# A change to a kernel

A Trainium2 kernel in raw Bass. Each change is traced through the code before it is run; then its result is given, and at the end why.

## The inputs

From the reference program:

~~~python
D_MODEL = 1024
BATCH = 1
SEQ = 512
DEPTH = 2
HEAD_DIM = 64
Q_BLOCK = 128
EPS = 1e-6
NEG_INF = -1e30
A_HEADS = 8
A_PATTERNS = ((128, 1), (512, 4), (2048, 16))
B_HEADS = 4
B_DK = 64
B_DV = 128
B_GATE_RANK = 16
B_GATE_TAU = 16.0
B_CHUNK = 64
C_HEADS = 8
C_KV_HEADS = 2
C_WINDOW = 128
D_HEADS = 8
D_Q_RANK = 384
D_KV_RANK = 256
D_NOPE = 64
D_ROPE = 32
D_V = 64
ROPE_BASE = 10000.0
D_FF = -(-8 * D_MODEL // (3 * 256)) * 256
L0_IN_SIZES = (A_HEADS * HEAD_DIM, A_HEADS * HEAD_DIM, A_HEADS * HEAD_DIM,
               B_HEADS * B_DK, B_HEADS * B_DK, B_HEADS * B_DV, B_HEADS * B_DV, B_GATE_RANK)
L0_IN = sum(L0_IN_SIZES)
L0_MIX = A_HEADS * HEAD_DIM + B_HEADS * B_DV
L1_IN_SIZES = (C_HEADS * HEAD_DIM, C_KV_HEADS * HEAD_DIM, C_KV_HEADS * HEAD_DIM,
               D_Q_RANK, D_KV_RANK, D_ROPE)
L1_IN = sum(L1_IN_SIZES)
L1_MIX = C_HEADS * HEAD_DIM + D_HEADS * D_V
N_EVEN = (DEPTH + 1) // 2
N_ODD = DEPTH // 2
GRID_W = 64
CTX_LEN = 256
N_MIXERS = 2
def setup_inputs(seed=0):
    out = dict(first_inputs(seed))
    for name, value in second_inputs(seed + 1).items():
        if name != "x":
            out[name + "_2"] = value
    return out
def setup_inputs(seed=0):
    import zlib
    import numpy as np
    out = dict(_drawn_inputs(seed))
    spreads = {}
    factors = {'norm_ffn_post': 3.097,
     'gla_norm': 3.304,
     'mla_q_norm': 8.0,
     'mla_kv_norm': 7.469,
     'ctx_2': 2.899,
     'c_ctx_2': 3.631,
     'norm1_g_2': 2.757,
     'norm2_g_2': 3.103,
     'ga_b_in_2': 8.0,
     'ga_ln_g_2': 8.0,
     'ga_ln_b_2': 8.0,
     'ga_b_s_2': 5.233,
     'ga_b_out_2': 8.0,
     'rw_w1_2': 8.0,
     'rw_w2_2': 8.0,
     'rw_a0_2': 3.274,
     'rw_a1_2': 6.447,
     'rw_a2_2': 6.36,
     'rw_k_k_2': 172.128,
     'rw_k_a_2': 2.945,
     'rw_ln_g_2': 6.78,
     'rw_ln_b_2': 62.059,
     'moe_b_grp_2': 8.0,
     'moe_b_exp_2': 8.0,
     'swa_sinks': 24.155}
    for name, (base, spread) in spreads.items():
        noise = np.random.default_rng([zlib.crc32(name.encode()), seed]).standard_normal(out[name].shape)
        drawn = base * np.exp(spread * noise) if base else spread * noise
        out[name] = jnp.asarray(drawn.astype(out[name].dtype))
    for name, factor in factors.items():
        out[name] = (out[name] * factor).astype(out[name].dtype)
    return out
~~~

## The kernel

This version passes the check below. Parts that the changes do not touch are left out, as marked.

~~~python
import math
from contextlib import ExitStack
import numpy as np
import concourse.bass as bass
from concourse import mybir
F32 = mybir.dt.float32
F32R = mybir.dt.float32r
I32 = mybir.dt.int32
ACT = mybir.ActivationFunctionType
ALU = mybir.AluOpType
AX = mybir.AxisListType
P = 128
D = 1024
# ... lines 14 to 21 left out
class Stage:
    zeroed = []
# ... lines 24 to 29 left out
    def sb(self, name, shape, dt=F32):
        return self.stack.enter_context(self.nc.sbuf_tensor(f"{self.name}_{name}", shape, dt))
    def ps(self, name, shape, dt=F32):
        return self.stack.enter_context(self.nc.psum_tensor(f"{self.name}_{name}", shape, dt))
    def sem(self, name):
        s = self.nc.alloc_semaphore(f"{self.name}_{name}")
        self.sems.append(s)
        return s
    def block(self):
        return self.nc.Block()
    def __exit__(self, *exc):
        self.stack.close()
        if exc[0] is None:
            for s in Stage.zeroed:
# ... lines 44 to 46 left out
            Stage.zeroed = self.sems
def twice(x):
    return x.rearrange("p (o n) -> p o n", o=1).broadcast_to([x.shape[0], 2, x.shape[1]])
class Chain:
    def __init__(self, eng, sem, base=0):
        self.eng, self.sem, self.base, self.n = eng, sem, base, 0
# ... lines 53 to 62 left out
def project(nc, name, hT, n_tok, jobs, const=None, parts=None, mix=None):
    with Stage(nc, name) as st:
# ... lines 65 to 76 left out
        stored, mixed = st.sem("stored"), st.sem("mixed")
# ... lines 78 to 99 left out
        with st.block() as block:
            @block.sync
            def _(sp):
                def store(c):
# ... lines 104 to 107 left out
                    for dst, src in jobs[c].get("stores", ()):
                        sp.dma_start(dst, src).then_inc(stored, 16)
# ... lines 110 to 129 left out
                if n_stores:
                    sp.wait_ge(stored, 16 * n_stores)
# ... lines 132 to 179 left out
def project_split(nc, name, hT, n_tok, jobs, const=None, parts=None, mix=None):
    RAW = 4
    with Stage(nc, name) as st:
# ... lines 183 to 192 left out
        stored, mixed = st.sem("stored"), st.sem("mixed")
# ... lines 194 to 216 left out
        with st.block() as block:
            @block.sync
            def _(sp):
                def store(c):
# ... lines 221 to 224 left out
                    for dst, src in jobs[c].get("stores", ()):
                        sp.dma_start(dst, src).then_inc(stored, 16)
# ... lines 227 to 234 left out
                if n_stores:
                    sp.wait_ge(stored, 16 * n_stores)
# ... lines 237 to 304 left out
def copy_to(dest, columns=None):
    def epi(which, engine, chain, j, n0, ps):
        ps = ps[:, 0:columns or ps.shape[1]]
        if which == "act":
            return engine.activation(dest(j, n0), ps, ACT.Copy)
        return engine.tensor_copy(dest(j, n0), ps)
    return epi
def norm_transpose(nc, name, S, tiles, hT, cols=None, rows=None, h_dram=None, scaled=True, lo=None):
    T = len(tiles)
# ... lines 314 to 316 left out
    with Stage(nc, name) as st:
# ... lines 318 to 327 left out
        stored = [st.sem("stored0"), st.sem("stored1")]
# ... lines 329 to 352 left out
        with st.block() as block:
# ... lines 354 to 365 left out
            def _(dve):
# ... lines 367 to 370 left out
                def make(t):
                    if t >= 2:
                        dve.wait_ge(turned, (t - 1) * halves)
                        if h_dram is not None:
                            dve.wait_ge(stored[t % 2], 16 * (t // 2))
# ... lines 376 to 411 left out
            if h_dram is not None:
                @block.sync
                def _(sp):
                    for t in range(T):
                        sp.wait_ge(xn_ready, t + 1)
                        sp.dma_start(h_dram[t * P:(t + 1) * P, :], xn[t % 2][:]).then_inc(stored[t % 2], 16)
                    for u in range(min(2, T)):
                        sp.wait_ge(stored[u], 16 * ((T - u + 1) // 2))
def residual_norm(nc, name, S, y, x_tiles, gain_row):
    T = len(x_tiles)
# ... lines 422 to 462 left out
def attention(nc, name, S, qT, kT, v, out, heads, dh, scale, back, group=1, slope0=None, rel=None, extra=None,
              causal=None, sinks=None):
    W = 4 * P
    with Stage(nc, name) as st:
# ... lines 467 to 474 left out
        logits = [st.sb(f"logits{b}", [P, W]) for b in range(2)]
# ... lines 476 to 490 left out
        stored = [st.sem(f"stored{u}") for u in range(2)]
# ... lines 492 to 497 left out
        with st.block() as block:
            @block.sync
            def _(sp):
# ... lines 501 to 505 left out
                def load(h, u):
                    hk = h // group if group > 1 else h
                    sp.dma_start(q[u][:], qT[bass.ds(h, 1), :, :].rearrange("a d t -> (a d) t")).then_inc(head_loaded[u], 16)
                    sp.dma_start(k[u][:], kT[bass.ds(hk, 1), :, :].rearrange("a d t -> (a d) t")).then_inc(head_loaded[u], 16)
                    sp.dma_start(vv[u][:], v.rearrange("(t p) c -> p t c", p=P)[:, :, bass.ds(hk * HD, HD)]).then_inc(head_loaded[u], 16)
                    if sinks is not None:
                        sp.dma_start(sink[u][:], sinks[bass.ds(h, 1)].partition_broadcast(P)).then_inc(head_loaded[u], 16)
                def store(h, u):
                    sp.wait_ge(out_scaled, h * NT + NT + AHEAD)
                    sp.dma_start(out.rearrange("(t p) c -> p t c", p=P)[:, :, bass.ds(h * HD, HD)], o[u][:]).then_inc(stored[u], 16)
                load(0, 0)
                load(1, 1)
                with sp.Fori(0, heads // 2 - 1) as i:
                    for u in range(2):
                        store(2 * i + u, u)
                        sp.wait_ge(stored[u], 16 * i + 16)
                        load(2 * i + 2 + u, u)
                for u in range(2):
                    store(heads - 2 + u, u)
                    sp.wait_ge(stored[u], 16 * (heads // 2))
            @block.tensor
            def _(pe):
                pe.sem_inc(scores_ready, AHEAD)
                pe.sem_inc(turned, AHEAD)
                pe.sem_inc(out_ready, AHEAD)
# ... lines 531 to 563 left out
            def _(act):
                act.sem_inc(probs_ready, AHEAD)
                with act.Fori(0, heads // 2) as i:
                    for u in range(2):
                        for b in range(NT):
# ... lines 569 to 574 left out
                            act.activation(probs[b % 2][:, 0:w], logits[b % 2][:, 0:w], ACT.Exp, bias=negtop[b % 2][:],
                                           accum_out=den[b % 2][:]).then_inc(probs_ready, 1)
            @block.vector
            def _(dve):
                dve.sem_inc(max_ready, AHEAD)
                dve.sem_inc(turned_copied, AHEAD)
                dve.sem_inc(out_scaled, AHEAD)
# ... lines 582 to 588 left out
                def biggest(n, u, b, steps):
# ... lines 590 to 592 left out
                    dve.sem_inc(unit_begun, 1)
                    steps.step(nc.vector.tensor_tensor_reduce(out=logits[b % 2][:, 0:w], in0=ps_s[b % 2][:, 0:w], in1=bias[u][:, W - w:W],
# ... lines 595 to 632 left out
def attention_tables():
# ... lines 634 to 638 left out
    return {
# ... lines 640 to 642 left out
        "zero_extra": np.zeros((P, 4 * P), f),
# ... lines 644 to 646 left out
def gla_decay(nc, name, S, z, log_a):
    width = z.shape[1] * z.shape[2]
    with Stage(nc, name) as st:
        t1, t2 = st.sb("t1", [P, width]), st.sb("t2", [P, width])
        act_step, dve_step, stored = st.sem("act_step"), st.sem("dve_step"), st.sem("stored")
        zf = z[:].rearrange("p t c -> p (t c)")
        with st.block() as block:
# ... lines 654 to 666 left out
            def _(sp):
                sp.wait_ge(dve_step, 2)
                sp.dma_start(log_a.rearrange("(t p) c -> p t c", p=P), t1[:].rearrange("p (t c) -> p t c", t=NT)).then_inc(stored, 16)
                sp.wait_ge(stored, 16)
def gla(nc, name, S, qT, kT, v, r, log_a, tri, norm_row, out, col0):
    NC = SEQ // B_CHUNK
    with Stage(nc, name) as st:
# ... lines 674 to 689 left out
        const_loaded, loaded, stored = st.sem("const_loaded"), [st.sem(f"loaded{u}") for u in range(2)], st.sem("stored")
# ... lines 691 to 696 left out
        with st.block() as block:
            @block.sync
            def _(sp):
                sp.dma_start(trit[:], tri).then_inc(const_loaded, 16)
                sp.dma_start(normt[:], norm_row.partition_broadcast(P)).then_inc(const_loaded, 16)
                def load(h, u):
                    for dst, src in ((qs, qT), (ks, kT)):
                        sp.dma_start(dst[u][:], src[bass.ds(h, 1), :, :].rearrange("a d t -> (a d) t")).then_inc(loaded[u], 16)
                    for dst, src, w in ((vts, v, B_DV), (rts, r, B_DV), (las, log_a, B_DK)):
                        sp.dma_start(dst[u][:], src.rearrange("(t p) c -> p t c", p=P)[:, :, bass.ds(h * w, w)]).then_inc(loaded[u], 16)
                load(0, 0)
                load(1, 1)
                sp.sem_inc(o_free, 1)
                def finish(h, u):
                    sp.wait_ge(dve_step, h * V + V)
                    sp.sem_inc(inputs_free, 1)
                    sp.dma_start(out.rearrange("(t p) c -> p t c", p=P)[:, :, bass.ds(h * B_DV + col0, B_DV)], o[:]).then_inc(stored, 16)
                def release(h):
                    sp.wait_ge(stored, 16 * h + 16)
                    sp.sem_inc(o_free, 1)
# ... lines 717 to 725 left out
            def _(pe):
                pe.wait_ge(const_loaded, 32)
                with pe.Fori(0, B_HEADS // 2) as i:
                    for u in range(2):
# ... lines 730 to 742 left out
                        pe.sem_inc(pe_passed, 1)
# ... lines 744 to 778 left out
            def _(dve):
                dve.wait_ge(const_loaded, 32)
                with dve.Fori(0, B_HEADS // 2) as i:
                    for u in range(2):
# ... lines 783 to 788 left out
                        steps.mark(nc.vector.tensor_tensor(chunks(mid), c3, c3[:, :, B_CHUNK // 2 - 1:B_CHUNK // 2].broadcast_to([B_DK, NC, B_CHUNK]), ALU.subtract))
                        steps.step(nc.vector.tensor_tensor(chunks(last), c3[:, :, B_CHUNK - 1:B_CHUNK].broadcast_to([B_DK, NC, B_CHUNK]), c3, ALU.subtract))
# ... lines 791 to 795 left out
                        steps.mark(nc.vector.tensor_tensor(att[:], p_att[:], trit[:].rearrange("s (a c) -> s a c", a=1).broadcast_to([P, NT, P]), ALU.mult))
# ... lines 797 to 818 left out
def swiglu_up(nc, name, h_hi, h_lo, w_gate_up, guT, cond, ada_w, ada, spare):
    AC = ada_w.shape[1] // (FT + 2)
    assert AC * (FT + 2) == ada_w.shape[1]
    with Stage(nc, name) as st:
# ... lines 823 to 835 left out
        with st.block() as block:
            @block.sync
            def _(sp):
                def load(s):
                    sp.dma_start(w[:], w_gate_up[bass.ds(s, 1)].rearrange("a p g k f -> (a p) g k f")).then_inc(loaded, 16)
                def load_ada(c, u):
                    sp.dma_start(ada_buf[u], ada_w[:, bass.ds(c * AC, AC)].rearrange("(k p) n -> p k n", p=P)).then_inc(ada_loaded[u], 16)
# ... lines 843 to 857 left out
            def _(pe):
                pe.sem_inc(up_ready, AHEAD)
# ... lines 860 to 897 left out
            def _(dve):
                dve.sem_inc(multiplied, AHEAD)
                def ada_terms(c, u, k0):
                    dve.wait_ge(ada_loaded[u], 16 * k0 + 16)
                    for n in range(TERMS):
                        k, which = n // 2, n % 2
                        dst, src = ada[:, which, bass.ds(c * AC, AC)], ada_buf[u][:, k, :]
# ... lines 905 to 911 left out
                    dve.sem_inc(ada_done, 1)
                for u in range(2):
                    ada_terms(u, u, 0)
                with dve.Fori(0, FT // 2) as i:
                    for u in range(2):
# ... lines 917 to 919 left out
                        nc.vector.tensor_tensor(guT[:, bass.ds(s, 1), :].rearrange("p a t -> p (a t)"), sg[u][:], p_u[u][:], ALU.mult).then_inc(multiplied, 1)
# ... lines 921 to 929 left out
def mla_heads(nc, name, S, q, kv, k_rope, cos, sin, qT_d, kT_d, v_d):
    half = D_ROPE // 2
    HQ = D_NOPE + D_ROPE
    with Stage(nc, name) as st:
# ... lines 934 to 942 left out
        stored, v_stored = [st.sem(f"stored{b}") for b in range(4)], st.sem("v_stored")
# ... lines 944 to 948 left out
        with st.block() as block:
            @block.sync
            def _(sp):
# ... lines 952 to 955 left out
                for g in range(G):
                    sp.wait_ge(emptied[g % 2], g // 2 + 1)
                    dst = qT_d if g < D_HEADS else kT_d
                    sp.dma_start(dst[g % D_HEADS], outT[g % 4][:]).then_inc(stored[g % 4], 16)
                for b in range(4):
                    sp.wait_ge(stored[b], 16 * (G // 4))
# ... lines 962 to 966 left out
            def empty(which, engine, eng, g):
                eng.wait_ge(turned, g + 1)
                if g >= 4:
                    eng.wait_ge(stored[g % 4], 16 * (g // 4))
# ... lines 971 to 975 left out
            def _(dve):
                steps = Chain(dve, dve_step)
                dve.wait_ge(loaded, 32)
                for t in range(NT):
                    x1, x2 = q4[:, t, :, D_NOPE:D_NOPE + half], q4[:, t, :, D_NOPE + half:HQ]
                    c = ct[:, t:t + 1, :].broadcast_to([P, D_HEADS, half])
                    s = sn[:, t:t + 1, :].broadcast_to([P, D_HEADS, half])
# ... lines 983 to 994 left out
                for t in range(NT):
                    steps.mark(nc.vector.tensor_copy(kk[:, t, :, D_NOPE:HQ], kp[:, t:t + 1, :].broadcast_to([P, D_HEADS, D_ROPE])))
# ... lines 997 to 1050 left out
def first_block(nc, S, a, x_tiles, hT, mods):
# ... lines 1052 to 1062 left out
    with ExitStack() as mem:
        def sb(n, shape):
            return mem.enter_context(nc.sbuf_tensor(n, shape, F32))
# ... lines 1066 to 1091 left out
    with ExitStack() as mem:
        def sb(n, shape):
            return mem.enter_context(nc.sbuf_tensor(n, shape, F32))
# ... lines 1095 to 1133 left out
def modulation(nc, name, S, ada, bias_cols, gcol, cols, mods):
    N = N_MOD * KD
    with Stage(nc, name) as st:
# ... lines 1137 to 1140 left out
        summed, biased, turned, copied, dve_step, stored = (st.sem(n) for n in ("summed", "biased", "turned", "copied", "dve_step", "stored"))
        with st.block() as block:
# ... lines 1143 to 1168 left out
            def _(sp):
                for w in range(2):
                    sp.wait_ge(copied, w + 1)
                    sp.dma_start(mods[w].rearrange("(k p) -> k p", p=P), rows[w][:]).then_inc(stored, 16)
                sp.wait_ge(stored, 32)
# ... lines 1174 to 1229 left out
                    steps.mark(nc.vector.bn_aggr(mv[:], stats[:].rearrange("p b s -> p (b s)")))
                    steps.wait()
                    nc.vector.tensor_scalar(variance[:], mv[:, 1:2], 1.0, None, ALU.mult).then_inc(var_ready, 1)
                    dve.wait_ge(rms_ready, t + 1)
                    steps.step(nc.vector.reciprocal(rstd[:], rms[:]))
                    steps.step(nc.vector.tensor_scalar(v[:, t, :], v[:, t, :], mv[:, 0:1], rstd[:, 0:1], ALU.subtract, ALU.mult))
                    steps.step(nc.vector.tensor_tensor(v[:, t, :], v[:, t, :], gain[:], ALU.mult))
                    nc.vector.tensor_tensor(v[:, t, :], v[:, t, :], shift[:], ALU.add).then_inc(normed, 1)
                    if t:
                        gate(t - 1)
                gate(NA - 1)
            @block.scalar
            def _(act):
                for t in range(NA):
                    act.wait_ge(var_ready, t + 1)
                    nc.scalar.activation(rms[:], variance[:], ACT.Sqrt, bias=S.eps[:, 1:2]).then_inc(rms_ready, 1)
            @block.tensor
            def _(pe):
                pe.wait_ge(loaded, 64)
                for t in range(NA):
                    pe.wait_ge(normed, t + 1)
                    for q in range(4):
                        n = 4 * t + q
                        if n >= 8:
                            pe.wait_ge(emptied, n - 7)
                        for g in range(4):
                            gg = 4 * q + g
                            nc.tensor.matmul(banks[n % 8][:, g, :], v[:, t, gg * P:(gg + 1) * P], ws[:, gg, :], start=True, stop=False)
                            mm = nc.tensor.matmul(banks[n % 8][:, g, :], S.ones[0:1, :], bs[0:1, gg, :], start=False, stop=True)
                        mm.then_inc(mixed, 1)
UNIT = 64
# ... lines 1261 to 1267 stand in the diff
    with Stage(nc, name) as st:
        def sb(n, shape, dt=F32):
            return st.sb(n, shape, dt)
# ... lines 1271 to 1276 stand in the diff
        el, el2, sc1 = sb("el", [P, T, 8]), sb("el2", [P, T, 8]), sb("sc1", [P, T, 8])
        oh = [sb(f"oh{n}", [P, T, 8]) for n in range(2)]
        top = [sb(f"top{n}", [P, T]) for n in range(2)]
        first = sb("first", [P, T])
        diff, ediff, den, share = sb("diff", [P, T]), sb("ediff", [P, T]), sb("den", [P, T]), sb("share", [P, T])
        E = [sb(f"E{n}", [P, T, 4, 8]) for n in range(2)]
        both = sb("both", [P, T, N_EXP])
        steps_of, base, spill = sb("steps", [P, M]), sb("base", [P, N_EXP]), sb("spill", [P, N_EXP])
        over = sb("over", [P, N_EXP, M])
        counts, blocks, ends, starts = sb("counts", [P, N_EXP]), sb("blocks", [P, N_EXP]), sb("ends", [P, N_EXP]), sb("starts", [P, N_EXP])
        place, late, picked = sb("place", [P, T, N_EXP]), sb("late", [P, T, N_EXP]), sb("picked", [P, T, N_EXP])
        destf = sb("destf", [P, 2, T])
        past, owner, owner_i = sb("past", [P, N_EXP]), sb("owner", [P, 1]), sb("owner_i", [P, 1], I32)
        evens, begun = sb("evens", [P, spill_pairs]), sb("begun", [P, spill_pairs])
# ... lines 1291 to 1297 stand in the diff
            return x.rearrange("p (t o) -> p t o", o=1).broadcast_to([P, T, n])
        def table_row(x, n):
            return x.rearrange("p (o n) -> p o n", o=1).broadcast_to([P, T, n])
        consts = ((rank4, a["rank8"][:, 4:8]), (rank8, a["rank8"]), (before, a["before"]), (column, a["column"]),
                  (tokens, a["token_ids"][:, 0:T]), (evens, a["evens"][:, 0:spill_pairs]),
                  (steps_of, a["unit_steps"][:, 0:M]), (base, a["unit_base"]), (spill, a["unit_spill"]))
        LOADED = 16 * len(consts)
        with st.block() as block:
            @block.sync
            def _(sp):
                for dst, src in consts:
# ... lines 1309 to 1321 stand in the diff
                for n in range(2):
                    for t in range(T):
                        pool.indirect_dma_start(table, bass.IndirectOffsetOnAxis(dest[:, n, t:t + 1], 0), tokens[:, t:t + 1], None).then_inc(scattered, 16)
                pool.wait_ge(scattered, 16 * 2 * T)
            @block.scalar
            def _(act):
                act.wait_ge(shifted, 1)
                nc.scalar.activation(ge[:], gd[:], ACT.Exp).then_inc(exp_ready, 1)
                act.wait_ge(differed, 1)
                nc.scalar.activation(ediff[:], diff[:], ACT.Exp).then_inc(exp_ready, 1)
            @block.tensor
            def _(pe):
                pe.wait_ge(loaded, LOADED)
                pe.wait_ge(rank_ready, 1)
                for t in range(T):
                    for t2 in range(t + 1):
                        nc.tensor.matmul(p_pos[:, t, :], before[:] if t2 == t else S.ones[:], both[:, t2, :], start=(t2 == 0), stop=(t2 == t))
                for t in range(T):
                    mm = nc.tensor.matmul(p_cnt[:], S.ones[:], both[:, t, :], start=(t == 0), stop=(t == T - 1))
                mm.then_inc(counted, 1)
            @block.vector
            def _(dve):
                c = Chain(dve, dve_step)
                V = nc.vector
                dve.wait_ge(loaded, LOADED)
                gl = logits[:, :, 0:4]
                c.step(V.tensor_reduce(gm[:], gl, AX.X, ALU.max))
                V.tensor_tensor(gd[:], gl, bc(gm[:], 4), ALU.subtract).then_inc(shifted, 1)
                dve.wait_ge(exp_ready, 1)
                c.mark(V.tensor_reduce(gsum[:], ge[:], AX.X, ALU.add))
                c.step(V.tensor_scalar(gs[:], gd[:], 0.0, None, ALU.is_ge))
                c.step(V.tensor_tensor(gs[:], gs[:], table_row(rank4[:], 4), ALU.mult))
                c.step(V.tensor_reduce(gtop[:], gs[:], AX.X, ALU.max))
                c.step(V.tensor_tensor(goh[:], gs[:], bc(gtop[:], 4), ALU.is_equal))
                goh8 = goh[:].rearrange("p t (g o) -> p t g o", o=1).broadcast_to([P, T, 4, 8])
                c.step(V.tensor_tensor(part[:], logits[:, :, 4:36].rearrange("p t (g e) -> p t g e", g=4), goh8, ALU.mult))
# ... lines 1358 to 1360 left out
                for n, src in enumerate((el, el2)):
# ... lines 1362 to 1368 left out
                    for t in range(T):
                        c.mark(V.tensor_tensor(E[n][:, t], goh[:, t, :].rearrange("p (g o) -> p g o", o=1).broadcast_to([P, 4, 8]),
                                               oh[n][:, t:t + 1, :].broadcast_to([P, 4, 8]), ALU.mult))
# ... lines 1372 to 1377 left out
                c.step(V.reciprocal(weight[:, 0, :], den[:]))
                c.mark(V.tensor_tensor(weight[:, 1, :], weight[:, 0, :], ediff[:], ALU.mult))
                dve.wait_ge(counted, 1)
                c.step(V.tensor_copy(counts[:], p_cnt[:]))
                c.step(V.tensor_tensor(over[:], counts[:].rearrange("p (e o) -> p e o", o=1).broadcast_to([P, N_EXP, M]),
                                       steps_of[:].rearrange("p (o m) -> p o m", o=1).broadcast_to([P, N_EXP, M]), ALU.is_gt))
# ... lines 1384 to 1393 left out
                V.tensor_copy(dest[:], destf[:]).then_inc(placed, 1)
# ... lines 1395 to 1402 left out
def slot_source(s, e, w_gu, w_d):
    if s < KD // 2:
        return w_gu[bass.ds(e, 1), :, 2 * s:2 * s + 2].rearrange("a p k g f -> (a p) k (g f)")
    d = s - KD // 2
    return w_d[bass.ds(e, 1), :, 2 * d:2 * d + 2].rearrange("a p k f -> (a p) k f")
def first_weights(nc, name, ring, slot_loaded, w_gu, w_d):
    with Stage(nc, name) as st:
        with st.block() as block:
            @block.sync
            def _(sp):
                for s in range(RING):
                    for half in range(2):
                        sp.dma_start(ring[:, s, half], slot_source(s, half, w_gu, w_d)).then_inc(slot_loaded[s], 16)
def experts_run(nc, name, S, spill_pairs, table, experts, h, w_gu, w_d, y, ring, slot_loaded):
    KH = HID // P
    GU = KD // 2
    halves = (slice(0, UNIT), slice(UNIT, P))
    n_spill = 2 * spill_pairs
    with Stage(nc, name) as st:
        erow = st.sb("experts", [1, n_spill + 1], I32)
        rows = st.sb("rows", [P, 1], I32)
        xg, xT = st.sb("xg", [P, D]), st.sb("xT", [P, KD, P])
        sg, act_in = st.sb("gate", [P, HID]), st.sb("gated", [P, HID])
        aT = st.sb("gatedT", [P, KH, P])
        yo = st.sb("y", [P, D])
        p_x = [st.ps(f"p_x{n}", [P, 4, P]) for n in range(2)]
        p_g, p_u, p_a = st.ps("p_g", [P, HID]), st.ps("p_u", [P, HID]), st.ps("p_a", [P, KH, P])
        p_y = [st.ps(f"p_y{n}", [P, BANK]) for n in range(2)]
        experts_loaded, rows_loaded = st.sem("experts_loaded"), st.sem("rows_loaded")
        gathered = S.gathered
        slot_used = st.sem("slot_used")
        x_turned, x_copied = st.sem("x_turned"), [st.sem("x_copied0"), st.sem("x_copied1")]
# ... lines 1435 to 1441 stand in the diff
        with st.block() as block:
            @block.sync
            def _(sp):
                sp.dma_start(erow[:], experts[0:n_spill + 1].rearrange("(o b) -> o b", o=1)).then_inc(experts_loaded, 16)
                def load_rows(i):
                    sp.dma_start(rows[:], table[bass.ds(i * P, P), :]).then_inc(rows_loaded, 16)
                def refill(i, pair):
                    for s in range(RING):
                        sp.wait_ge(slot_used, RING * (i - 1) + s + 1)
                        for half in range(2):
                            sp.dma_start(ring[:, s, half], slot_source(s, pair[half], w_gu, w_d)).then_inc(slot_loaded[s], 16)
                def store(i):
                    sp.wait_ge(y_copied[0], i + 2)
                    sp.wait_ge(y_copied[1], i + 2)
                    sp.dma_start(y[bass.ds(i * P, P), :], yo[:]).then_inc(stored, 16)
                load_rows(0)
                spilled = spilled_pairs(sp)
                with sp.Fori(0, BASE_PAIRS - 1) as i:
                    sp.wait_ge(gathered, 16 * i + 16)
                    load_rows(i + 1)
                    refill(i + 1, (2 * i + 2, 2 * i + 3))
                    store(i)
                with sp.Fori(0, spill_pairs) as j:
                    with sp.If(j < spilled):
                        sp.wait_ge(gathered, 16 * j + 16 * BASE_PAIRS)
                        load_rows(j + BASE_PAIRS)
                        pair = [sp.value_load(erow[0:1, bass.ds(2 * j + half, 1)], min_val=0, max_val=N_EXP - 1) for half in range(2)]
                        refill(j + BASE_PAIRS, pair)
# ... lines 1470 to 1475 stand in the diff
                    pool.wait_ge(rows_loaded, 16 * i + 16)
                    pool.wait_ge(x_turned, 2 * i + 1)
                    pool.sem_inc(gather_free, 1)
                    pool.indirect_dma_start(xg[:], None, h, bass.IndirectOffsetOnAxis(rows[:, 0:1], 0)).then_inc(gathered, 16)
                spilled = spilled_pairs(pool)
                with pool.Fori(0, BASE_PAIRS) as i:
                    gather(i)
                with pool.Fori(0, spill_pairs) as j:
                    with pool.If(j < spilled):
                        gather(j + BASE_PAIRS)
                pool.wait_ge(gathered, 16 * spilled + 16 * BASE_PAIRS)
            @block.tensor
            def _(pe):
                spilled = spilled_pairs(pe)
                pe.sem_inc(x_turned, 1)
                def pair(i):
                    pe.wait_ge(gathered, 16 * i + 16)
                    for n in range(2):
                        for q in range(4):
                            d = 4 * n + q
                            mm = nc.tensor.transpose(p_x[n][:, q, :], xg[:, d * P:(d + 1) * P], S.ident[:, :])
                        mm.then_inc(x_turned, 1)
                    pe.wait_ge(x_copied[0], i + 1)
                    pe.wait_ge(x_copied[1], i + 1)
                    pe.wait_ge(gated, i + 1)
                    for s in range(GU):
                        pe.wait_ge(slot_loaded[s], 32 * i + 32)
                        for k in range(2):
                            kd = 2 * s + k
                            for g, p in enumerate((p_g, p_u)):
                                for half, r in enumerate(halves):
                                    mm = nc.tensor.matmul(p[r, :], xT[:, kd, r], ring[:, s, half, k, g * HID:(g + 1) * HID],
                                                          start=(kd == 0), stop=(kd == KD - 1), skip_group_check=True)
                        mm.then_inc(slot_used, 1)
                    pe.wait_ge(slot_used, RING * i + GU)
                    pe.sem_inc(products_ready, 1)
                    pe.wait_ge(gated, i + 2)
                    for k in range(KH):
                        mm = nc.tensor.transpose(p_a[:, k, :], act_in[:, k * P:(k + 1) * P], S.ident[:, :])
# ... lines 1515 to 1528 left out
                    pe.sem_inc(y_ready, 1)
                with pe.Fori(0, BASE_PAIRS) as i:
                    pair(i)
                with pe.Fori(0, spill_pairs) as j:
                    with pe.If(j < spilled):
                        pair(j + BASE_PAIRS)
            @block.scalar
            def _(act):
                spilled = spilled_pairs(act)
                act.sem_inc(y_copied[0], 1)
                def pair(i):
# ... lines 1540 to 1547 left out
                    act.wait_ge(stored, 16 * i)
                    nc.scalar.activation(yo[:, 0:BANK], p_y[0][:], ACT.Copy).then_inc(y_copied[0], 1)
                with act.Fori(0, BASE_PAIRS) as i:
                    pair(i)
                with act.Fori(0, spill_pairs) as j:
                    with act.If(j < spilled):
                        pair(j + BASE_PAIRS)
            @block.vector
            def _(dve):
                spilled = spilled_pairs(dve)
                dve.sem_inc(gated, 1)
                dve.sem_inc(y_copied[1], 1)
                def pair(i):
# ... lines 1561 to 1566 left out
                    dve.wait_ge(stored, 16 * i)
                    nc.vector.tensor_copy(yo[:, BANK:D], p_y[1][:]).then_inc(y_copied[1], 1)
                with dve.Fori(0, BASE_PAIRS) as i:
                    pair(i)
                with dve.Fori(0, spill_pairs) as j:
                    with dve.If(j < spilled):
                        pair(j + BASE_PAIRS)
def combine(nc, name, S, streams, dest, weight, y):
    tiles = [(x, w) for w, (xs, _) in enumerate(streams) for x in xs]
    T = len(tiles)
    with Stage(nc, name) as st:
# ... lines 1578 to 1581 left out
        with st.block() as block:
# ... lines 1583 to 1587 left out
            def _(pool):
                for t in range(T):
                    if t >= 2:
                        pool.wait_ge(dve_step, 4 * (t - 1))
                    for n in range(2):
                        pool.indirect_dma_start(ya[n][t % 2][:], None, y, bass.IndirectOffsetOnAxis(dest[:, n, t:t + 1], 0)).then_inc(fetched[t % 2], 16)
# ... lines 1594 to 1596 left out
            def _(dve):
                steps = Chain(dve, dve_step)
                dve.wait_ge(loaded, 16 * len(streams))
                for t, (x, w) in enumerate(tiles):
                    dve.wait_ge(fetched[t % 2], 32 * (t // 2 + 1))
                    y0, y1 = ya[0][t % 2][:], ya[1][t % 2][:]
                    steps.step(nc.vector.tensor_scalar(y0, y0, weight[:, 0, t:t + 1], None, ALU.mult))
                    steps.step(nc.vector.scalar_tensor_tensor(out=y0, in0=y1, scalar=weight[:, 1, t:t + 1], in1=y0, op0=ALU.mult, op1=ALU.add))
# ... lines 1605 to 1609 left out
            "before": (i[:, None] < i[None, :]).astype(np.float32),
            "column": i[:, None].astype(np.float32), "evens": np.tile(np.arange(0, 2 * max(SPILL_PAIRS), 2, dtype=np.float32), (P, 1)),
            "unit_steps": np.tile(np.arange(UNIT, 2 * NA * UNIT, UNIT, dtype=np.float32), (P, 1)),
            "unit_base": np.tile(np.arange(0, N_EXP * UNIT, UNIT, dtype=np.float32), (P, 1)),
            "unit_spill": np.tile(UNIT * (N_EXP - 1 - np.arange(N_EXP, dtype=np.float32)), (P, 1)),
            "token_ids": (np.arange(NA)[None, :] * P + i[:, None]).astype(np.int32)}
SECOND_COLS = (("norm1_g_2", 2 * KD), ("ga_b_in_2_u", W_GMLP // P))
def moe(nc, name, S, a, layer, streams, hT, mods):
    tiles = [(t, w) for ts, w in streams for t in ts]
    T = len(tiles)
    spill_pairs = SPILL_PAIRS[layer]
    rows_all = (BASE_PAIRS + spill_pairs) * P
    assert 2 * spill_pairs >= 2 * T * P // UNIT - 1
    h = dram(nc, name + "_h", [T * P, D])
    table, experts = dram(nc, name + "_table", [rows_all, 1], I32), dram(nc, name + "_experts", [P], I32)
    y = dram(nc, name + "_y", [rows_all, D])
    w_gu, w_d = a["moe_w_gu_2"][layer], a["moe_w_down_2"][layer]
    slot_loaded = S.ring_sems[layer]
    with ExitStack() as mem:
        def sb(n, shape, dt=F32):
            return mem.enter_context(nc.sbuf_tensor(f"{name}_{n}", shape, dt))
        dest, weight = sb("dest", [P, 2, T], I32), sb("weight", [P, 2, T])
        with ExitStack() as mem1:
            ring = mem1.enter_context(nc.sbuf_tensor(f"{name}_ring", [P, RING, 2, 2, D], F32))
            first_weights(nc, name + "w", ring, slot_loaded, w_gu, w_d)
            with ExitStack() as mem2:
                rows = [[mem2.enter_context(nc.sbuf_tensor(f"{name}_row{w}{n}", [P, D], F32)) for n in range(2)] for w in range(len(streams))]
                modulation_rows(nc, name + "m", mods, a["norm2_g_2"][layer], [(r[0][:], r[1][:]) for r in rows])
                norm_transpose(nc, name + "n", S, [t for t, _ in tiles], hT, rows=[(rows[w][0][:], rows[w][1][:]) for _, w in tiles], h_dram=h)
                logits = mem2.enter_context(nc.sbuf_tensor(f"{name}_logits", [P, T, 36], F32))
                brow = mem2.enter_context(nc.sbuf_tensor(f"{name}_brow", [1, P], F32))
                load_all(nc, name + "b", [(brow[:], a["moe_b_2"][layer].rearrange("(o c) -> o c", o=1))])
# ... lines 1642 to 1648 stand in the diff
        combine(nc, name + "c", S, [(ts, mods[w, 5 * D:6 * D]) for ts, w in streams], dest, weight, y)
def gmlp(nc, S, a, x_tiles, c_tiles, hT, mods):
    with ExitStack() as mem:
        def sb(n, shape):
            return mem.enter_context(nc.sbuf_tensor("gm_" + n, shape, F32))
        uT = sb("uT", [P, GROUPS, ALL])
        bias_u = S.second_cols[:, 2 * KD:2 * KD + W_GMLP // P]
        with ExitStack() as mem2:
            v = mem2.enter_context(nc.sbuf_tensor("gm_v", [P, NA, W_GMLP], F32))
            brow = mem2.enter_context(nc.sbuf_tensor("gm_brow", [1, W_GMLP], F32))
            load_all(nc, "gmb", [(brow[:], a["ga_b_in_2_v"].rearrange("(o c) -> o c", o=1))])
            def epi_u(c):
                def epi(which, engine, chain, j, n0, ps):
                    f = 4 * c + j
                    return engine.activation(uT[:, f, n0:n0 + ps.shape[1]], ps, ACT.Gelu, bias=bias_u[:, f:f + 1])
                return epi
            def epi_v(c):
                def epi(which, engine, chain, j, n0, ps):
                    return engine.activation(v[:, j, c * BANK:(c + 1) * BANK], ps, ACT.Gelu)
                return epi
            w = a["ga_w_in_2"]
            jobs = [dict(w=w[:, c * BANK:(c + 1) * BANK], mode="F", eng="act", epi=epi_u(c)) for c in range(4)]
            jobs += [dict(w=w[:, W_GMLP + c * BANK:W_GMLP + (c + 1) * BANK], mode="T", eng="act", bias=brow[0:1, c * BANK:(c + 1) * BANK], epi=epi_v(c)) for c in range(4)]
            project_split(nc, "gmi", hT, ALL, jobs, const={"ones": S.ones})
            spatial_gate(nc, "gms", S, uT, v, (a["ga_ln_g_2"], a["ga_ln_b_2"]), a["ga_w_sT_2"], a["ga_b_s_2"])
        brow = sb("brow_out", [1, D])
        gates = [sb(f"gate{w}", [P, D]) for w in range(2)]
        W = BANK
        tmp = sb("tmp", [P, 2, W])
        load_all(nc, "gmc", [(brow[:], a["ga_b_out_2"].rearrange("(o c) -> o c", o=1))] +
                 [(gates[w][:], mods[w, 2 * D:3 * D].partition_broadcast(P)) for w in range(2)])
        tiles = x_tiles + c_tiles
# ... lines 1681 to 1691 left out
def second_layout(inp):
# ... lines 1693 to 1702 left out
    out["moe_w_route_2"] = np.ascontiguousarray(np.concatenate([g("moe_w_grp_2"), g("moe_w_exp_2"), np.zeros((2, D, P - 36), np.float32)], 2))
    out["moe_b_2"] = np.ascontiguousarray(np.concatenate([g("moe_b_grp_2"), g("moe_b_exp_2"), np.zeros((2, P - 36), np.float32)], 1))
# ... lines 1705 to 1752 left out
def rwkv_scan(nc, name, S, a, kF, rF, sgF, aF, vS, yS, bS):
# ... lines 1754 to 1762 left out
    with Stage(nc, name) as st:
        sb = st.sb
# ... lines 1765 to 1784 left out
        T = sb("T", [P, STEPS, P])
# ... lines 1786 to 1797 left out
        names = ("lw_ready sq_ready g_ready ss_ready nrm_ready exp_ready cleared bd_ready pb_ready pb_masked pn_ready pn_masked tr_ready tr_copied "
# ... lines 1799 to 1814 left out
        def over4(m):
            return m.rearrange("p (o t) -> p o t", o=1).broadcast_to([P, 4, P])
# ... lines 1817 to 1825 left out
        with st.block() as block:
            @block.sync
            def _(sp):
                for dst, src in ((masks, "rw_masks"), (join, "rw_join"), (join0, "rw_join0"), (keep, "rw_keep"), (halves, "rw_halves")):
                    sp.dma_start(dst[:], a[src]).then_inc(s["const_loaded"], 16)
                def load(h):
                    hs = bass.ds(h * HK, HK)
# ... lines 1833 to 1835 left out
                    sp.dma_start(cols[:], a["rw_cols"][bass.ds(h, 1)].rearrange("a p c -> (a p) c")).then_inc(s["loaded"], 16)
                def load_v(h, u):
                    for z, rows in ((0, lo), (1, hi)):
                        sp.dma_start(vs[u][rows, :, :], vS[z].rearrange("s t c -> t s c")[:, :, bass.ds(h * HK, HK)]).then_inc(v_loaded[u], 16)
                def store(d, src, h, sem):
                    for z, rows in ((0, lo), (1, hi)):
                        sp.dma_start(d[z].rearrange("(c t) n -> t c n", t=CH)[:, :, bass.ds(h * HK, HK)], src[rows, :, :]).then_inc(sem, 16)
# ... lines 1843 to 1845 left out
                def factors(h):
# ... lines 1847 to 1849 left out
                    sp.sem_inc(s["y_free"], 1)
                    sp.sem_inc(s["bonus_free"], 1)
                def body(h, u, k, walk, ahead):
# ... lines 1853 to 1863 left out
                    sp.sem_inc(s["bonus_free"], 1)
                    if walk:
                        sp.wait_ge(s["stored_y"], walk[0] * 32 + 32)
                        sp.sem_inc(s["y_free"], 1)
# ... lines 1868 to 1871 left out
            def _(pool):
                for x in (*at_ctx, *at_rt, bh, kh, rk):
                    nc.gpsimd.memset(x[:], 0.0).then_inc(s["cleared"], 1)
# ... lines 1875 to 1886 left out
                def factors(h):
                    pool.wait_ge(s["cleared"], 7)
# ... lines 1889 to 1965 left out
            def _(dve):
                dve.wait_ge(s["const_loaded"], 80)
                dve.wait_ge(s["cleared"], 7)
# ... lines 1969 to 1982 left out
                def factor_part(c, h, u, slot):
# ... lines 1984 to 1988 left out
                    if slot == 2:
                        c.step(V.scalar_tensor_tensor(out=cs(G), in0=cs(L)[:, :, CH - 1:CH].broadcast_to([P, STEPS, CH]), scalar=-0.5, in1=cs(L), op0=ALU.mult, op1=ALU.add))
# ... lines 1991 to 2022 left out
                def body(h, u, k, walk, ahead):
# ... lines 2024 to 2050 left out
                    V.tensor_tensor(yb[lo, :, :], vs[u][lo, CSTEPS:, :], bon[lo, :].rearrange("p (c o) -> p c o", o=1).broadcast_to([HK, lat, HK]), ALU.mult)
                    V.tensor_tensor(yb[hi, ::-1, :], vs[u][hi, CSTEPS:, :], bon[hi, :].rearrange("p (c o) -> p c o", o=1).broadcast_to([HK, lat, HK]), ALU.mult).then_inc(s["bonus_done"], 1)
# ... lines 2053 to 2196 left out
def rwkv_tables():
    i = np.arange(CH)
    z1 = np.zeros((CH, CH))
# ... lines 2200 to 2215 left out
def rwkv_join(nc, name, S, a, yS, bS, gate, out):
    with Stage(nc, name) as st:
# ... lines 2218 to 2227 left out
        def per_head(x):
            return x[:].rearrange("p (h o) -> p h o", o=1).broadcast_to([P, HEADS, HK])
# ... lines 2230 to 2382 left out
def final_norm(nc, S, x_tiles, gain, out):
    T = len(x_tiles)
    with Stage(nc, "fin") as st:
# ... lines 2386 to 2389 left out
        stored = st.sem("stored")
        with st.block() as block:
            @block.sync
            def _(sp):
                sp.dma_start(row[:], gain.partition_broadcast(P)).then_inc(row_loaded, 16)
                for t in range(T):
                    sp.wait_ge(scaled, t + 1)
                    sp.dma_start(out[t * P:(t + 1) * P, :], y[:, t, :]).then_inc(stored, 16)
                sp.wait_ge(stored, 16 * T)
# ... lines 2399 to 2424 left out
def network(nc, a, out):
    Stage.zeroed = []
    S = Shared()
    with ExitStack() as mem:
        def sb(n, shape):
            return mem.enter_context(nc.sbuf_tensor(n, shape, F32))
        S.ring_sems = [[nc.alloc_semaphore(f"slot_loaded{l}{n}") for n in range(RING)] for l in range(2)]
        S.pool_sems = [[nc.alloc_semaphore(f"pool_dma{l}{n}") for n in range(7)] for l in range(2)]
        S.ident, S.ones, S.eps = sb("identity", [P, P]), sb("ones", [P, P]), sb("epsilons", [P, 4])
        S.eps6 = S.eps[:, 0:1]
        S.first_cols, S.second_cols, S.rw_cols = sb("first_columns", [P, 37]), sb("second_columns", [P, 32]), sb("rwkv_columns", [P, 88])
        mod_cols = sb("mod_columns", [P, 2, 4, KD])
        S.mod_cols = [[(mod_cols[:, l, 0], mod_cols[:, l, 1]), (mod_cols[:, l, 2], mod_cols[:, l, 3])] for l in range(2)]
        S.ada_cols, S.cond = sb("ada_columns", [P, 2, N_MOD * KD]), sb("condition", [P, KD, 2])
        S.rw_norm1 = S.rw_cols[:, 10 * KD:11 * KD]
# ... lines 2440 to 2442 left out
        def take_hT():
            taken.append(1)
            return hT_mem.enter_context(nc.sbuf_tensor(f"hT{len(taken)}", [P, KD, ALL], F32))
        S.take_hT, S.free_hT = take_hT, hT_mem.close
# ... lines 2447 to 2481 left out
~~~

## The check

Each version is built for the chip and then run in the instruction-level simulator with its race detector on. The run must end, and the outputs must be finite and agree with the reference within bounds. A version can fail by a data race, a semaphore race, a deadlock, NaN or inf, wrong values, a read of memory that it has not written, or a refusal by the build. The simulator fills memory that was never written with NaN and refuses most reads of bytes that still belong to an earlier tile.

## Change 1, to the kernel above

~~~diff
--- before.py
+++ after.py
@@ -1261,7 +1261,7 @@
 SPILL_PAIRS = (12, 8)
 BASE_PAIRS = N_EXP // 2
 RING = 6
-def route(nc, name, S, logits, T, spill_pairs, a, dest, weight, table, experts):
+def route(nc, name, S, logits, T, spill_pairs, a, dest, weight, table, experts, y):
     n_pairs = BASE_PAIRS + spill_pairs
     n_spill = 2 * spill_pairs
     M = 2 * T - 1
@@ -1271,6 +1271,7 @@
         rank4, rank8 = sb("rank4", [P, 4]), sb("rank8", [P, 8])
         before, column = sb("before", [P, P]), sb("column", [P, 1])
         tokens, zeros = sb("tokens", [P, T], I32), sb("zeros", [P, n_pairs], I32)
+        blank = sb("blank", [P, D])
         gm, gsum, gtop = sb("gm", [P, T]), sb("gsum", [P, T]), sb("gtop", [P, T])
         gd, ge, gs, goh = (sb(n, [P, T, 4]) for n in ("gd", "ge", "gs", "goh"))
         part = sb("part", [P, T, 4, 8])
@@ -1291,7 +1292,7 @@
         pairs, pairs_i = sb("pairs", [P, 1]), sb("pairs_i", [P, 1], I32)
         p_pos, p_cnt = st.ps("p_pos", [P, T, N_EXP]), st.ps("p_cnt", [P, N_EXP])
         loaded, dve_step, exp_ready, counted = st.sem("loaded"), st.sem("dve_step"), st.sem("exp_ready"), st.sem("counted")
-        stored, cleared, table_cleared = st.sem("stored"), st.sem("cleared"), st.sem("table_cleared")
+        stored, cleared, table_cleared, spill_cleared = st.sem("stored"), st.sem("cleared"), st.sem("table_cleared"), st.sem("spill_cleared")
         rank_ready, shifted, differed, placed, owned = (st.sem(n) for n in ("both_ready", "shifted", "differed", "placed", "owned"))
         scattered = S.scattered
         def bc(x, n):
@@ -1309,13 +1310,18 @@
                     sp.dma_start(dst[:], src).then_inc(loaded, 16)
                 sp.wait_ge(cleared, 1)
                 sp.dma_start(table.rearrange("(p b) o -> p (b o)", p=P), zeros[:]).then_inc(table_cleared, 16)
+                sp.wait_ge(cleared, 2)
+                sp.dma_start(y[BASE_PAIRS * P:n_pairs * P, :].rearrange("(b p) d -> p b d", p=P),
+                             blank[:].rearrange("p (o d) -> p o d", o=1).broadcast_to([P, spill_pairs, D])).then_inc(spill_cleared, 16)
                 sp.wait_ge(owned, 1)
                 sp.dma_start(experts[0:n_spill].rearrange("(p o) -> p o", o=1), owner_i[0:n_spill, :]).then_inc(stored, 16)
                 sp.dma_start(experts[n_spill:n_spill + 1].rearrange("(p o) -> p o", o=1), pairs_i[0:1, :]).then_inc(stored, 16)
                 sp.wait_ge(stored, 32)
+                sp.wait_ge(spill_cleared, 16)
             @block.gpsimd
             def _(pool):
                 nc.gpsimd.memset(zeros[:], 0).then_inc(cleared, 1)
+                nc.gpsimd.memset(blank[:], 0.0).then_inc(cleared, 1)
                 pool.wait_ge(placed, 1)
                 pool.wait_ge(table_cleared, 16)
                 pool.wait_ge(loaded, LOADED)
@@ -1435,7 +1441,7 @@
         products_ready, silu_ready, gated = st.sem("products_ready"), st.sem("silu_ready"), st.sem("gated")
         a_turned, a_copied, y_ready = st.sem("a_turned"), st.sem("a_copied"), st.sem("y_ready")
         y_copied = [st.sem("y_copied0"), st.sem("y_copied1")]
-        stored, gather_free = st.sem("stored"), st.sem("gather_free")
+        stored, all_stored, gather_free = st.sem("stored"), st.sem("all_stored"), st.sem("gather_free")
         def spilled_pairs(eng):
             eng.wait_ge(experts_loaded, 16)
             return eng.value_load(erow[0:1, n_spill:n_spill + 1], min_val=0, max_val=spill_pairs)
@@ -1470,6 +1476,7 @@
                         store(j + BASE_PAIRS - 1)
                 store(spilled + BASE_PAIRS - 1)
                 sp.wait_ge(stored, 16 * spilled + 16 * BASE_PAIRS)
+                sp.sem_inc(all_stored, 1)
             @block.gpsimd
             def _(pool):
                 def gather(i):
@@ -1642,7 +1649,7 @@
                 project(nc, name + "g", hT, T * P, [dict(w=a["moe_w_route_2"][layer], mode="T", bias=brow[:], epi=copy_to(lambda j, n0: logits[:, j, :], 36))],
                         const={"ones": S.ones})
                 S.scattered = S.pool_sems[layer][0]
-                route(nc, name + "r", S, logits, T, spill_pairs, a, dest, weight, table, experts)
+                route(nc, name + "r", S, logits, T, spill_pairs, a, dest, weight, table, experts, y)
             S.gathered = S.pool_sems[layer][1]
             experts_run(nc, name + "e", S, spill_pairs, table, experts, h, w_gu, w_d, y, ring, slot_loaded)
         S.fetched = S.pool_sems[layer][3:5]
~~~

### Trace

1. Hunks in order.
   - `route` takes a new argument `y`, the DRAM tensor [rows_all, D].
   - New SBUF tensor `blank` [P, D] F32, 4096 bytes per partition.
   - New semaphore `spill_cleared` in `route`.
   - On `sync` in `route`: a wait on `cleared` for 2, one DMA from `blank` to the spill rows of `y`, and a closing wait on `spill_cleared`. On `gpsimd`: a memset of `blank` that increments `cleared`.
   - New semaphore `all_stored` in `experts_run`.
   - On `sync` in `experts_run`: `sp.sem_inc(all_stored, 1)` after the last wait on `stored`.
   - The call in `moe` passes `y`.

2. Name and extent of `y`. `moe` sets `y = dram(nc, name + "_y", [rows_all, D])` before the call, with `rows_all = (BASE_PAIRS + spill_pairs) * P`. `route` has `n_pairs = BASE_PAIRS + spill_pairs`, so the slice ends exactly at `rows_all`. `unit_base` spans N_EXP units, and `logits[:, :, 4:36]` holds 32 experts, so N_EXP is 32 and BASE_PAIRS is 16. Layer 0 has 12 spill pairs: rows 2048 to 3583 of 3584. Layer 1 has 8: rows 2048 to 3071 of 3072. Nothing is out of bounds. `y` was already sliced by `y[bass.ds(i * P, P), :]`, and slicing followed by `rearrange` is used on `experts[0:n_spill]`.

3. Shapes of the new DMA. The destination `(b p) d -> p b d` with p=128 gives [128, 12, 1024], or [128, 8, 1024] in layer 1. The source `p (o d) -> p o d` with o=1, broadcast to [P, spill_pairs, D], has the same shape. `twice` builds its operand in the same form. The destination names every element once: row b*128+p for each (p, b). The source repeats `blank` with step 0, and the Trainium skill's DMA page allows a repeated source and warns about repeated destinations. Dim 0 of the SBUF side steps one partition; the later dims have steps 0 and 1, so nothing runs past the row of `blank`. The dtypes are F32 on both sides, so no cast on a `sync` DMA is requested. There are 128*12 = 1536 runs of 4096 bytes; over 16 engines that is 96 runs each. Even if each run were cut further, the count stays far below 65,535.

4. Who writes `blank` before the DMA reads it? `nc.gpsimd.memset(blank[:], 0.0).then_inc(cleared, 1)` writes all of [P, D]; `sp.wait_ge(cleared, 2)` precedes the DMA. Two increments exist in all, so 2 needs both memsets. The memset's destination is SBUF, which GpSimd may write.

5. Can the older wait now be met by the wrong increment? `sp.wait_ge(cleared, 1)` guards the read of `zeros`, and two instructions now increment `cleared`. Both are on GpSimd, `zeros` first. The GPSIMD page describes each core as working through its share in order and an instruction as complete only when all eight cores are done. The second cannot then complete before the first: on every core, share N ends before share N+1. Value 1 therefore means `zeros` is written. The page's caution about consecutive Pool instructions concerns one reading partitions that another core wrote; these memsets read nothing and write disjoint tensors. No second writer engine increments `cleared`. The question closes on the single-engine order.

6. Neighbours on GpSimd. After the memsets come `pool.wait_ge(placed, 1)`, `pool.wait_ge(table_cleared, 16)` and `pool.wait_ge(loaded, LOADED)`. Does the added `sync` work hold up any of them? `table_cleared` comes from a DMA issued after value 1 only, and `placed` from the Vector engine. The `sync` queue waits for `cleared` 2, reached without anything from `sync`: the second memset stands before every Pool wait. No cycle arises. The Vector engine needs `loaded`, whose DMAs are issued at the head of the `sync` body.

7. End of `route` on `sync`. `spill_cleared` has one incrementer, +16, and `sp.wait_ge(spill_cleared, 16)` is the full count, which means all data has landed. The store counts on `stored` are untouched: 16 + 16 = 32. `blank` may be released at stage exit because its reader has finished by then.

8. Does the zeroing of `y` collide with later writes? In `experts_run`, `store(i)` writes rows i*128 to i*128+127. Stores 0 to 15 write rows 0 to 2047, which the zeroing does not touch. `store(16)`, of the first spill block, writes rows 2048 to 2175, which it does. The zero DMA was waited to 16 on `sync`, and these stores are issued later from the same `sync` engine. The order holds through the completion semaphore, not through queue order. So a real row cannot be overwritten by a late zero. With `spilled` = s, blocks 16 to 15+s get products and the rest stay zero.

9. Does `combine` see changed values? It gathers `y` through `dest` rows. Rows holding routed tokens are written by `experts_run` as before. Any spill row that `experts_run` does not write turns from unwritten to zero, which cannot make a used value worse. The scatter into `table` and the gather from `h` do not involve `y`. `combine`'s gathers still come after the final wait on `stored`, `16 * spilled + 16 * BASE_PAIRS`.

10. `all_stored`. It is incremented once, after that final wait and outside both the `Fori` and the `If`, and no printed line waits on it. It can neither unblock nor block anything. Could its clear race? The lines of `Stage.__exit__` that clear and release semaphores are left out; the printed ones show `Stage.zeroed = self.sems`, so a stage's list is released at a later stage's exit. `st.sem` appends both new names to `self.sems`, so they share that treatment. With no waiter, no wait can be met by a stale value. The increment is a sequencer instruction behind a full wait.

11. Semaphore supply. `route` has 13 semaphores of its own printed, with `spill_cleared`; `experts_run` grows by one. `rwkv_scan` names far more in one stage, so one more here is not the peak unless released lists pile up, which the printed `zeroed` handling does not suggest.

12. Space for `blank`. Some resident tensors are left out, so a total cannot be formed exactly. Printed parts: the ring is 6*2*2*1024*4 = 96 KiB, `rows` at most 16 KiB, hT about 24 KiB at 768 tokens, and six residual tiles about 24 KiB if they are full width. `route`'s own tensors come to about 11 KiB before the change and 15 KiB after. The sum is near 180 KiB against roughly 208 KiB usable. `gmlp` has `uT` and `v` at 48 KiB each besides its projection buffers. A shortage from 4 KiB is unlikely.

13. Weighing. The riskiest new access is the DMA of zeros into rows 2048 onwards of `y`, which `experts_run` writes again. It is closed by `sp.wait_ge(spill_cleared, 16)`. Its source is closed by `sp.wait_ge(cleared, 2)`, and the shared count on `cleared` by both incrementers sitting in order on one engine. What remains is how strictly the race detector treats that shared count, and the unprinted space total. The forecast is a pass.

Verdict before the run: it passes the check (chance of passing: 93 in 100).

### Result

The version passed the check.

## Why change 1 passed

A near version failed with a semaphore race:

~~~text
SemaphoreRace: Activation (I-16136) waits for semaphore $177 moe0e_stored >= 288, which can be met by SP (I-15753) (incremented it to 288) and also by SP (I-15763) (incremented it to 432): on hardware the wait may pass after either.
~~~

From that version to this one (the hunks that bear on the fault; 7 others are left out):

~~~diff
--- before.py
+++ after.py
@@ -1310,11 +1311,16 @@
                 sp.wait_ge(cleared, 1)
                 sp.dma_start(table.rearrange("(p b) o -> p (b o)", p=P), zeros[:]).then_inc(table_cleared, 16)
+                sp.wait_ge(cleared, 2)
+                sp.dma_start(y[BASE_PAIRS * P:n_pairs * P, :].rearrange("(b p) d -> p b d", p=P),
+                             blank[:].rearrange("p (o d) -> p o d", o=1).broadcast_to([P, spill_pairs, D])).then_inc(spill_cleared, 16)
                 sp.wait_ge(owned, 1)
                 sp.dma_start(experts[0:n_spill].rearrange("(p o) -> p o", o=1), owner_i[0:n_spill, :]).then_inc(stored, 16)
                 sp.dma_start(experts[n_spill:n_spill + 1].rearrange("(p o) -> p o", o=1), pairs_i[0:1, :]).then_inc(stored, 16)
                 sp.wait_ge(stored, 32)
+                sp.wait_ge(spill_cleared, 16)
             @block.gpsimd
             def _(pool):
                 nc.gpsimd.memset(zeros[:], 0).then_inc(cleared, 1)
+                nc.gpsimd.memset(blank[:], 0.0).then_inc(cleared, 1)
                 pool.wait_ge(placed, 1)
                 pool.wait_ge(table_cleared, 16)
@@ -1471,8 +1475,7 @@
                         refill(j + BASE_PAIRS, pair)
                         store(j + BASE_PAIRS - 1)
-                    with sp.Else():
-                        sp.dma_start(y[bass.ds((j + BASE_PAIRS) * P, P), :], zeros[:]).then_inc(stored, 16)
                 store(spilled + BASE_PAIRS - 1)
-                sp.wait_ge(stored, 16 * (BASE_PAIRS + spill_pairs))
+                sp.wait_ge(stored, 16 * spilled + 16 * BASE_PAIRS)
+                sp.sem_inc(all_stored, 1)
             @block.gpsimd
             def _(pool):
~~~

The riskiest point is how the zeroing of the spill rows of `y` is counted. Here it is one DMA in `route` on its own `spill_cleared`, closed by `sp.wait_ge(spill_cleared, 16)` before `experts_run` stores to those rows.

In `experts_run`, each `store(i)` first waits for `y_copied[0]` and `y_copied[1]` at `i + 2`. Those counts come after the Activation and Vector engines' `wait_ge(stored, 16 * i)`. So at most one store is in flight, and only one increment can meet each wait.

The near version zeroed the unused blocks under `with sp.Else():` with `.then_inc(stored, 16)` and no wait. Its counts fit three spilled pairs: 15 stores in the base loop and 3 in the spill loop reach 288, then nine zero DMAs reach 432. Activation's `pair(18)` waits for 288. The message names both: I-15753 to 288, I-15763 to 432.

The deciding rule is the message's: an increment that can meet a wait in place of one that the wait counted must be ordered after the wait or after the increments that the wait counted. The DMA page agrees: two DMAs in flight on one semaphore can fill each other's count, since a DMA's engines finish independently. On a chip the near version could overwrite `yo` before its store has read it (not run).

The trace in hindsight. The forecast was right. Steps 7 and 8 decided it: `spill_cleared` has one incrementer, and its full count precedes the block stores. The trace did not examine why the Activation and Vector waits on `experts_run`'s `stored` stay unambiguous, which is where the near version broke; this change adds no increment to it.

Step 12 says `route`'s own tensors come to "about 11 KiB before the change"; the printed shapes at T = 6 total 10,168 bytes, about 9.9 KiB, and 14,264 after, before any padding. Step 12's overall sum rested partly on left-out allocations, and step 10 on left-out lines of `__exit__`. The pass settles the doubts about the space and about the checker's view of the two increments of `cleared`.

To carry over. When DMAs are added to clear rows that a later loop also stores, check which semaphore they increment: on the loop's own counter, with nothing ordering them after the pending wait or after the increments it counts, they can meet that wait in place of the real store.
